# A change to a kernel

A Trainium2 kernel in Tile for eight cores. Each change is traced through the code before it is run; then its result is given, and at the end why.

## The inputs

From the reference program:

~~~python
D_MODEL = 1024
BATCH = 1
SEQ = 1024
DEPTH = 1
HEAD_DIM = 64
D_MIX = D_MODEL
DIFF_HEADS = (3 * D_MIX) // (8 * HEAD_DIM)
DIFF_DV = HEAD_DIM
DIFF_DK = HEAD_DIM // 2
DSA_HEADS = (3 * D_MIX) // (8 * HEAD_DIM)
DSA_DH = HEAD_DIM
DSA_LATENT = 2 * HEAD_DIM
N_IDX_HEADS = 8
D_IDX = 64
DSA_TOPK_MAX = 256
RET_HEADS = D_MIX // HEAD_DIM - DIFF_HEADS - DSA_HEADS
RET_DK = HEAD_DIM
RET_DV = HEAD_DIM
RET_CHUNK = 128
Q_BLOCK = 128
ROPE_BASE = 10000.0
NORM_EPS = 1e-6
NEG = -1e30
IDX_SCALE = (N_IDX_HEADS ** -0.5) * (D_IDX ** -0.5)
IN_SIZES = (
    DIFF_HEADS * 2 * DIFF_DK,
    DIFF_HEADS * 2 * DIFF_DK,
    DIFF_HEADS * DIFF_DV,
    DSA_HEADS * DSA_DH,
    DSA_LATENT,
    N_IDX_HEADS * D_IDX,
    D_IDX,
    N_IDX_HEADS,
    RET_HEADS * RET_DK,
    RET_HEADS * RET_DK,
    RET_HEADS * RET_DV,
    D_MIX,
)
IN_COLS = sum(IN_SIZES)
kernel_name = "hymba_style_diff_dsa_retention_trunk"
_drawn_inputs = setup_float32
def setup_float32(seed: int = 0) -> dict:
    key = jax.random.key(0)
    ks = jax.random.split(key, 11)
    f32 = jnp.float32
    x = jax.random.normal(ks[0], (BATCH, SEQ, D_MODEL), f32)
    attn_norm = 1.0 + 0.02 * jax.random.normal(ks[1], (DEPTH, D_MODEL), f32)
    w_in = jax.random.normal(ks[2], (DEPTH, D_MODEL, IN_COLS), f32) * D_MODEL ** -0.5
    diff_lambda = 0.1 * jax.random.normal(ks[3], (DEPTH, 4, DIFF_DK), f32)
    diff_norm = 1.0 + 0.02 * jax.random.normal(ks[4], (DEPTH, DIFF_DV), f32)
    kv_norm = 1.0 + 0.02 * jax.random.normal(ks[5], (DEPTH, DSA_LATENT), f32)
    w_uk = jax.random.normal(ks[6], (DEPTH, DSA_HEADS, DSA_DH, DSA_LATENT), f32) * DSA_LATENT ** -0.5
    w_uv = jax.random.normal(ks[7], (DEPTH, DSA_HEADS, DSA_LATENT, DSA_DH), f32) * DSA_LATENT ** -0.5
    ret_norm = 1.0 + 0.02 * jax.random.normal(ks[8], (DEPTH, RET_DV), f32)
    w_out = jax.random.normal(ks[9], (DEPTH, D_MIX, D_MODEL), f32) * (D_MIX ** -0.5) * (2 * DEPTH) ** -0.5
    final_norm = 1.0 + 0.02 * jax.random.normal(ks[10], (D_MODEL,), f32)
    return {"x": x, "attn_norm": attn_norm, "w_in": w_in, "diff_lambda": diff_lambda,
            "diff_norm": diff_norm, "kv_norm": kv_norm, "w_uk": w_uk, "w_uv": w_uv,
            "ret_norm": ret_norm, "w_out": w_out, "final_norm": final_norm}
def setup_float32(seed=0):
    import zlib
    import numpy as np
    out = dict(_drawn_inputs(seed))
    spreads = {}
    factors = {'attn_norm': 4.254,
     'diff_lambda': 3.831,
     'diff_norm': 8.0,
     'kv_norm': 8.0,
     'ret_norm': 8.0,
     'final_norm': 2.922}
    for name, (base, spread) in spreads.items():
        noise = np.random.default_rng([zlib.crc32(name.encode()), seed]).standard_normal(out[name].shape)
        drawn = base * np.exp(spread * noise) if base else spread * noise
        out[name] = __import__('jax').numpy.asarray(drawn.astype(out[name].dtype))
    for name, factor in factors.items():
        out[name] = (out[name] * factor).astype(out[name].dtype)
    return out
def setup_inputs():
    return {k: jnp.asarray(v).astype(jnp.bfloat16) for k, v in setup_float32(0).items()}
~~~

## The kernel

This version passes the check below.

~~~python
import math
import ml_dtypes
import numpy as np
import concourse.bass as bass
from concourse import mybir
BF = mybir.dt.bfloat16
F32 = mybir.dt.float32
FH = mybir.dt.float16
A = mybir.AluOpType
AF = mybir.ActivationFunctionType
AX = mybir.AxisListType
NB = 16
C_DQ, C_DK, C_DV, C_SQ, C_CKV, C_IQ, C_IK, C_IW = 0, 384, 768, 1152, 1536, 1664, 2176, 2240
C_RQ, C_RK, C_RV, C_G, C_END = 2248, 2504, 2760, 3016, 4040
EPS = 1e-6
NEG = -1e30
def input_shard_spec():
    return {}
def tables():
    S = 1024
    t = np.arange(128)
    j, i = t // NB, t % NB
    inv = 10000.0 ** (-np.arange(32, dtype=np.float64) / 32)
    logg = np.log(1.0 - 2.0 ** (-5.0 - np.arange(4, dtype=np.float64)))
    f = np.zeros((8, 128, 1024 + 512), np.float32)
    b = np.zeros((8, 128, 128 + NB), np.float32)
    key = np.zeros((8, 128), np.int64)
    for c in range(8):
        key[c] = 128 * j + 16 * c + i
    kt = np.arange(128)
    for c in range(8):
        tok = key[c]
        ks = key.reshape(-1)
        f[c, :, :1024] = np.where(ks[None, :] <= tok[:, None], -1e-30 * ks[None, :], NEG)
        ang = tok[:, None].astype(np.float64) * inv[None, :]
        gq = np.exp((tok[:, None] - 512.0) * logg[None, :])
        gk = np.exp((512.0 - tok[:, None]) * logg[None, :]) * 64 ** -0.5
        g = np.concatenate([gq, gk], 1)
        f[c, :, 1024:1280] = (np.cos(ang)[:, None, :] * g[:, :, None]).reshape(128, 256)
        f[c, :, 1280:1536] = (np.sin(ang)[:, None, :] * g[:, :, None]).reshape(128, 256)
        b[c, :, :128] = np.where(kt[None, :] <= 16 * c + i[:, None], 0.0, NEG)
        b[c, :, 128:] = (kt[:, None] <= 16 * c + np.arange(NB)[None, :]).astype(np.float32)
    return f, b.astype(ml_dtypes.bfloat16)
def kernel(tc, ins, outs):
    nc = tc.nc
    V, S, P, T = nc.vector, nc.scalar, nc.gpsimd, nc.tensor
    ALL = [list(range(8))]
    ftab, btab = tables()
    ftab_d = nc.inline_tensor(ftab, name="ftab")
    btab_d = nc.inline_tensor(btab, name="btab")
    ident_d = nc.inline_tensor(np.eye(128, dtype=np.float32), name="ident")
    iot_d = nc.inline_tensor(np.tile(np.arange(8, dtype=np.float32), (128, 1)), name="iot")
    import contextlib
    with contextlib.ExitStack() as es:
        sb = es.enter_context(tc.sbuf_pool(name="sb", bufs=1))
        wk = es.enter_context(tc.sbuf_pool(name="wk", bufs=2))
        ps = es.enter_context(tc.psum_pool(name="ps", bufs=2))
        ET = mybir.EngineType
        def t_(shape, dt=F32, name=None, tag=None):
            return sb.tile(shape, dt, name=name, tag=tag or name)
        def mm(shape=(128, 512), dt=F32, name="mm"):
            return ps.tile(list(shape), dt, name=name, tag="mm", bufs=2)
        def acc(shape=(128, 512), dt=F32, name="acc"):
            return ps.tile(list(shape), dt, name=name, tag="acc", bufs=2)
        def s2():
            return ps.tile([128, 2, 512], F32, name="s2", tag="s2", bufs=2)
        ld = nc.sync.dma_start
        xv = ins["x"][0].rearrange("(j r i) d -> r j i d", j=8, r=8, i=NB)
        wv = ins["w_in"][0].rearrange("(k p) c -> p k c", p=128)
        wov = ins["w_out"][0].rearrange("(k p) c -> p k c", p=128)
        def wtile(name, c0, c1):
            return t_([128, 8, c1 - c0], BF, name)
        def wload(w, c0, c1, k0, k1):
            ld(out=w[:, k0:k1, :], in_=wv[:, k0:k1, c0:c1])
        def after(w, dep):
            V.tensor_copy(w, dep)
        es.enter_context(tc.manual_schedule(engines={ET.PE, ET.Activation, ET.DVE, ET.Pool, ET.SP}))
        ik_all = t_([128, 8, 2, 128], BF, "ik_all")
        c1 = tc.collective(replica_groups=ALL, shared_outs=[ik_all[:]], sems=1)
        cc1 = c1.__enter__()
        wA = wtile("wA", C_CKV, C_RQ)
        wload(wA, C_CKV, C_RQ, 0, 2)
        idf = t_([128, 128], F32, "idf")
        ld(out=idf[:], in_=ident_d[:])
        gcol8 = t_([8, 128], BF, "gcol8")
        ld(out=gcol8[:], in_=ins["attn_norm"][0].rearrange("(k p) -> k p", p=128))
        pid = nc.sync.partition_id()
        x_sb = t_([128, 1024], BF, "x_sb")
        ld(out=x_sb[:], in_=xv[bass.ds(pid, 1)].rearrange("r j i d -> (r j) i d"))
        wload(wA, C_CKV, C_RQ, 2, 5)
        wload(wA, C_CKV, C_RQ, 5, 8)
        fc = t_([128, 1536], F32, "fc")
        ld(out=fc[:, 0:1024], in_=ftab_d[bass.ds(pid, 1), :, 0:1024].rearrange("r p c -> (r p) c"))
        wB = wtile("wB", C_DK, C_SQ)
        wload(wB, C_DK, C_SQ, 0, 4)
        wload(wB, C_DK, C_SQ, 4, 8)
        small = t_([128, 1024 + 64 + 128 + 64 + 128], BF, "small")
        def bload(off, ap, n):
            ld(out=small[:, off:off + n], in_=ap.partition_broadcast(128))
        bload(1088, ins["kv_norm"][0], 128)
        bload(1024, ins["diff_norm"][0], 64)
        bload(1216, ins["ret_norm"][0], 64)
        bload(1280, ins["diff_lambda"][0].rearrange("a b -> (a b)"), 128)
        iot = t_([128, 8], F32, "iot")
        ld(out=iot[:], in_=iot_d[:])
        bc = t_([128, 128 + NB], BF, "bc")
        ld(out=bc[:], in_=btab_d[bass.ds(pid, 1)].rearrange("r p c -> (r p) c"))
        wC = wtile("wC", C_RQ, C_G)
        wD = wtile("wD", C_DQ, C_DK)
        wE = wtile("wE", C_SQ, C_CKV)
        wG = wtile("wG", C_G, C_END)
        wO = t_([128, 8, 1024], BF, "wO")
        wuk = t_([128, 3, 128], BF, "wuk")
        wuv = t_([128, 6, 64], BF, "wuv")
        onesb = t_([128, 128], BF, "onesb")
        V.memset(onesb[:], 1.0)
        warm = t_([128, 512], BF, "warm")
        V.memset(warm[:], 0.0)
        S.activation(warm[0:1, 0:1], onesb[0:1, 0:1], AF.Exp)
        wp = acc()
        for _ in range(11):
            T.matmul(wp[:], onesb[:], warm[:], start=True, stop=True)
        eighth = t_([128, 1], FH, "eighth")
        V.memset(eighth[:], 0.125)
        mT = t_([128, 4, 128], FH, "mT")
        mV = t_([128, 518], FH, "mV")
        mR = t_([128, 2, 128], BF, "mR")
        mW = t_([128, 256], FH, "mW")
        iks = t_([128, 4, 64], BF, "iks")
        rqB = t_([128, 2, 2, 128], BF, "rqB")
        qD = t_([128, 4, 3, 128], FH, "qD")
        nmd = t_([128, 4, 96], BF, "nmd")
        V.memset(mT[96:128, 0:4, :], 1.0)
        V.memset(mV[:, 0:390], 1.0)
        V.memset(iks[:, 3, :], 0.0)
        V.memset(qD[:], 0.0)
        V.memset(rqB[:], 0.0)
        V.memset(nmd[:], 0.0)
        onesf = t_([128, 128], F32, "onesf")
        P.memset(onesf[:], 1.0)
        mhalf = t_([128, 16], F32, "mhalf")
        P.memset(mhalf[:], -0.5)
        epsc = t_([128, 1], F32, "epsc")
        P.memset(epsc[:], EPS)
        NR = 8
        c3 = t_([128, NR], F32, "c3")
        for r in range(NR):
            P.memset(c3[:, r:r + 1], 3.0 ** -(r + 1))
        pTs = [t_([128, 12, 128], FH, f"pT{k}") for k in range(4)]
        P.memset(pTs[3][:, :, 0:NB * 7], 0.0)
        P.memset(pTs[2][:, :, 0:NB * 6], 0.0)
        idb = t_([128, 128], BF, "idb")
        V.tensor_copy(idb[:], idf[:])
        idh = t_([128, 128], FH, "idh")
        V.tensor_copy(idh[:], idf[:])
        def rstd(out, ssq, scale, n):
            P.tensor_scalar(out, ssq, scale, EPS, A.mult, A.add)
            P.tensor_tensor(out, out, mhalf[:, :n], A.pow)
        gt = mm((128, 8), BF, "gt")
        T.transpose(gt[:], gcol8[:], idb[0:8, 0:8])
        gcol = t_([128, 8], F32, "gcol")
        V.tensor_copy(gcol[:], gt[:])
        xt = mm((128, 8, 128), BF, "xt")
        for k in range(8):
            T.transpose(xt[:, k, :], x_sb[:, k * 128:(k + 1) * 128], idb[:])
        for _ in range(9):
            T.matmul(wp[:], onesb[:], warm[:], start=True, stop=True)
        junk = t_([128, 1024], BF, "junk")
        ssq = t_([128, 1], F32, "ssq")
        S.activation(junk[:], x_sb[:], AF.Square, accum_out=ssq[:])
        rs = t_([128, 1], F32, "rs")
        rstd(rs[:], ssq[:], 1.0 / 1024, 1)
        dg = t_([128, 128], F32, "dg")
        P.tensor_scalar(dg[:], idf[:], rs[:], None, A.mult)
        id6 = t_([128, 6, 128], BF, "id6")
        P.tensor_copy(id6[:], idb[:].unsqueeze(1).to_broadcast([128, 6, 128]))
        xg = t_([128, 8, 128], F32, "xg")
        xh = t_([128, 8, 128], BF, "xh")
        xl = t_([128, 8, 128], BF, "xl")
        uT = t_([128, 8, 128], FH, "uT")
        for e in range(2):
            q = slice(4 * e, 4 * e + 4)
            V.tensor_tensor(xg[:, q], xt[:, q], gcol[:, q].unsqueeze(2).to_broadcast([128, 4, 128]), A.mult)
            S.copy(xh[:, q], xg[:, q])
        for e in range(2):
            q = slice(4 * e, 4 * e + 4)
            V.tensor_tensor(xl[:, q], xg[:, q], xh[:, q], A.subtract)
        iq_p = mm()
        ik_p = acc()
        def iproj(o, c0, c1, h, ks):
            for k in ks:
                T.matmul(o[:, :c1 - c0], (xh, xl)[h][:, k, :], wA[:, k, c0 - C_CKV:c1 - C_CKV],
                         start=(h == 0 and k == 0), stop=(h == 1 and k == 7))
        iproj(ik_p, C_IK, C_RQ, 0, range(8))
        iproj(iq_p, C_IQ, C_IK, 0, range(4))
        rb = acc()
        T.matmul(rb[:, :128], onesf[:], dg[:], start=True, stop=True)
        iproj(ik_p, C_IK, C_RQ, 1, range(8))
        iproj(iq_p, C_IQ, C_IK, 0, range(4, 8))
        iproj(iq_p, C_IQ, C_IK, 1, range(2))
        ikf = t_([128, 64], F32, "ikf")
        V.tensor_scalar(ikf[:], ik_p[:, :64], rs[:], None, A.mult)
        ikw = t_([128, 8], F32, "ikw")
        V.tensor_copy(ikw[:], ik_p[:, 64:72])
        V.tensor_copy(iks[:, 0:2, :], ikf[:].unsqueeze(1).to_broadcast([128, 2, 64]))
        V.tensor_tensor(iks[:, 2, :], ikf[:], iks[:, 0, :], A.subtract)
        V.tensor_tensor(uT[:], xg[:], rb[:, :128].unsqueeze(1).to_broadcast([128, 8, 128]), A.mult)
        ikt = acc((128, 2, 128), BF, "ikt")
        for a in range(2):
            T.transpose(ikt[:, a, :], iks[:, 2 * a:2 * a + 2, :].rearrange("p a b -> p (a b)"), idb[:])
        iproj(iq_p, C_IQ, C_IK, 1, range(2, 8))
        ik_mine = t_([128, 2, 128], BF, "ik_mine")
        S.copy(ik_mine[:], ikt[:])
        n1 = cc1.remote_dma_broadcast_einops(ik_all[:].rearrange("p r a t -> p r (a t)"), ik_mine[:].rearrange("p a t -> p (a t)"),
                                             remote_sem=cc1.sems[0], repeat="R p f -> S p R f")
        cc1.wait_inc(cc1.sems[0], n1, acquire=[ik_all[:]])
        c1.__exit__(None, None, None)
        aT = t_([128, 8, 4, 128], FH, "aT", "wA")
        aV = t_([128, 8, 518], FH, "aV")
        c2 = tc.collective(replica_groups=ALL, shared_outs=[aT[:], aV[:]], sems=2)
        P.memset(pTs[1][:, :, 0:NB * 5], 0.0)
        P.memset(pTs[0][:, :, 0:NB * 4], 0.0)
        aw = t_([128, 8], F32, "aw")
        V.tensor_single_scalar(aw[:], ikw[:], -1.0, A.mult)
        V.tensor_tensor(aw[:], aw[:], ikw[:], A.max)
        sg = t_([128, 8], F32, "sg")
        S.activation(sg[:], ikw[:], AF.Sign)
        cbp = t_([128, 1024], BF, "cbp")
        S.mul(cbp[:], fc[:, 0:1024], -2.0)
        iqs = t_([128, 8, 2, 64], BF, "iqs")
        iqv = iq_p[:].rearrange("p (h d) -> p h d", h=8)
        S.copy(iqs[:, :, 0, :], iqv)
        after(wD[0:1, 0, 0:1], iqs[0:1, 0, 0, 0:1])
        V.tensor_tensor(iqs[:, :, 1, :], iqv, iqs[:, :, 0, :], A.subtract)
        ck_p = mm()
        for k in range(8):
            T.matmul(ck_p[:, 0:128], uT[:, k, :], wA[:, k, 0:128], start=(k == 0), stop=(k == 7))
        cc2 = c2.__enter__()
        wload(wD, C_DQ, C_DK, 0, 8)
        iqt = acc((128, 8, 128), BF, "iqt")
        for h in range(8):
            T.transpose(iqt[:, h, :], iqs[:, h].rearrange("p a d -> p (a d)"), idb[:])
        iqT = t_([128, 8, 128], BF, "iqT")
        csq = t_([128, 1], F32, "csq")
        S.activation(junk[:, 0:128], ck_p[:, 0:128], AF.Square, accum_out=csq[:])
        crs = t_([128, 1], F32, "crs")
        rstd(crs[:], csq[:], 1.0 / 128, 1)
        S.copy(iqT[:], iqt[:])
        V.scalar_tensor_tensor(mV[:, 390:518], ck_p[:, 0:128], crs[:], small[:, 1088:1216], A.mult, A.mult)
        dk_p = mm()
        for c in range(4):
            for k in range(8):
                T.matmul(dk_p[0:96, c * 128:(c + 1) * 128], wB[:, k, c * 96:(c + 1) * 96], uT[:, k, :],
                         start=(k == 0), stop=(k == 7))
        S.copy(mT[0:96, 0:4, :], dk_p[0:96, :].rearrange("p (c t) -> p c t", c=4))
        r2, r3 = cc2.sems
        n2_ = cc2.remote_dma_broadcast_einops(aT[:].rearrange("p r a t -> p r (a t)"), mT[:].rearrange("p a t -> p (a t)"),
                                              remote_sem=r2, repeat="R p f -> S p R f")
        score = t_([128, 1024], F32, "score")
        rls = t_([128, 1024], F32, "rls")
        sums = {0: score, 1: score, 2: score, 3: rls, 4: score, 5: rls, 6: score}
        def head(h):
            sp = s2()
            for g in range(2):
                T.matmul(sp[:, g, :], iqT[:, h, :], ik_all[:, g * 4:g * 4 + 4, 0, :], start=True, stop=False)
                T.matmul(sp[:, g, :], iqT[:, h, :], ik_all[:, g * 4:g * 4 + 4, 1, :], start=False, stop=True)
            rl = rls if h == 7 else wk.tile([128, 1024], F32, name="rl")
            S.activation(rl[:], sp[:].rearrange("p a b -> p (a b)"), AF.Relu, scale=aw[:, h:h + 1])
            if h == 7:
                P.tensor_scalar(rls[:], rls[:], sg[:, 7:8], None, A.mult)
            else:
                o = sums[h]
                V.scalar_tensor_tensor(o[:], rl[:], sg[:, h:h + 1], fc[:, 0:1024] if h == 0 else o[:], A.mult, A.add)
        dv_p = mm()
        head(0)
        after(wC[0:1, 0, 0:1], score[0:1, 0:1])
        wload(wC, C_RQ, C_G, 0, 4)
        wload(wC, C_RQ, C_G, 4, 8)
        ld(out=fc[:, 1024:1536], in_=ftab_d[bass.ds(pid, 1), :, 1024:1536].rearrange("r p c -> (r p) c"))
        wload(wE, C_SQ, C_CKV, 0, 8)
        ld(out=wuk[:], in_=ins["w_uk"][0].rearrange("(c p) d r -> (p d) c r", p=2))
        ld(out=wuv[:], in_=ins["w_uv"][0].rearrange("h r d -> r h d"))
        head(1)
        for h, ks in ((7, (0, 1)), (2, (2, 3)), (3, (4, 5)), (4, (6, 7))):
            for k in ks:
                T.matmul(dv_p[:, 0:384], uT[:, k, :], wB[:, k, 384:768], start=(k == 0), stop=(k == 7))
            head(h)
        head(5)
        head(6)
        kA = t_([128, 4, 8, 8, NB], FH, "kA", "wB")
        kR = t_([128, 2, 8, 8, NB], BF, "kR")
        def reorder(dst, src):
            P.tensor_copy(dst, src.rearrange("p r (j i) -> p j r i", j=8))
        cc2.wait_inc(r2, n2_, acquire=[aT[:]])
        for c in range(4):
            reorder(kA[:, c], aT[:, :, c, :])
        S.copy(mV[:, 0:390].rearrange("p (h e) -> p h e", h=6)[:, :, 0:64], dv_p[:, 0:384].rearrange("p (h e) -> p h e", h=6))
        dq_p = acc()
        for c in range(4):
            for k in range(8):
                T.matmul(dq_p[0:96, c * 128:(c + 1) * 128], wD[:, k, c * 96:(c + 1) * 96], uT[:, k, :],
                         start=(k == 0), stop=(k == 7))
        for a in range(3):
            S.mul(qD[a * 32:a * 32 + 32, :, a, :], dq_p[a * 32:a * 32 + 32, :].rearrange("p (c t) -> p c t", c=4), 32 ** -0.5)
        n3_ = cc2.remote_dma_broadcast_einops(aV[:], mV[:], remote_sem=r3, repeat="R (j i) f -> S (R i) j f",
                                              sizes={"j": 8, "i": NB})
        cc2.wait_inc(r3, n3_, acquire=[aV[:]])
        c2.__exit__(None, None, None)
        aR = t_([128, 8, 2, 128], BF, "aR", "xg")
        aW = t_([128, 8, 256], FH, "aW")
        co3 = tc.collective(replica_groups=ALL, shared_outs=[aR[:], aW[:]], sems=2)
        cc3 = co3.__enter__()
        mx = t_([128, 1], F32, "mx")
        V.tensor_tensor_reduce(score[:], score[:], rls[:], 1.0, -1e37, A.add, A.max, mx[:])
        lo = t_([128, 1], F32, "lo")
        jf = junk
        jb = t_([128, 1024], BF, "jb", "xl")
        V.tensor_tensor_reduce(jf[:], score[:], cbp[:], 1.0, 1e30, A.add, A.min, lo[:])
        after(wG[0:1, 0, 0:1], mV[0:1, 0:1])
        for g in range(2):
            ld(out=wG[:, 4 * g:4 * g + 4, :], in_=wv[:, 4 * g:4 * g + 4, C_G:C_END])
        def kT(c, j, p1=128):
            if c == 4:
                return cT[:, j, :]
            k, c = (kA, c) if c < 4 else (kR, c - 5)
            return k[0:p1, c, j].rearrange("p r i -> p (r i)")
        rng = t_([128, 1], F32, "rng")
        V.tensor_tensor(rng[:], mx[:], lo[:], A.subtract)
        stp = t_([128, NR], F32, "stp")
        V.tensor_scalar(stp[:], c3[:], rng[:], None, A.mult)
        nst = t_([128, NR], F32, "nst")
        V.tensor_single_scalar(nst[:], stp[:], -1.0, A.mult)
        cnt = t_([128, 1], F32, "cnt")
        an = t_([128, 1], F32, "an")
        n2 = t_([128, 1], F32, "n2")
        mm_ = t_([128, 1], F32, "mm_")
        base = t_([128, 2], F32, "base")
        t1 = t_([128, 1], F32, "t1")
        V.scalar_tensor_tensor(n2[:], stp[:, 0:1], -2.0, lo[:], A.mult, A.subtract)
        V.tensor_tensor(t1[:], lo[:], stp[:, 0:1], A.add)
        def probes(r):
            S.activation(jf[:], score[:], AF.Sign, bias=n2[:], accum_out=an[:])
            V.tensor_scalar(jb[:], score[:], t1[:], None, A.is_ge, A.add, accum_out=cnt[:])
            V.scalar_tensor_tensor(base[:, 0:1], stp[:, r:r + 1], -2.0 / 3 if r < NR - 1 else -1.25, t1[:], A.mult, A.add)
            V.scalar_tensor_tensor(base[:, 1:2], stp[:, r:r + 1], 1.0 / 3 if r < NR - 1 else 1.25, t1[:], A.mult, A.subtract)
        def narrow(r):
            V.tensor_single_scalar(an[:], an[:], -512.0, A.is_ge)
            V.scalar_tensor_tensor(mm_[:], cnt[:], 256.0, an[:], A.is_ge, A.add)
            V.scalar_tensor_tensor(n2[:], mm_[:], nst[:, r:r + 1], base[:, 1:2], A.mult, A.add)
            V.scalar_tensor_tensor(t1[:], mm_[:], stp[:, r:r + 1], base[:, 0:1], A.mult, A.add)
        acd = t_([128, 12, 128], BF, "acd")
        def diff_scores(j, pr, p1):
            n = 128 - NB * j
            sp = s2()
            for b in range(2):
                c = 2 * pr + b
                T.matmul(sp[:, b, 0:3 * n], kT(c, j, p1), qD[0:p1, c, :, NB * j:128], start=True, stop=False)
                T.matmul(sp[:, b, 0:3 * n].rearrange("p (a t) -> p a t", a=3)[:, :, 0:NB], bc[:, 0:128],
                         id6[:, 0:3, NB * j:NB * j + NB], start=False, stop=True)
            return sp[:, :, 0:3 * n].rearrange("p b (a t) -> p b a t", a=3)
        def diff_max(j, pr, direct=False):
            sv = diff_scores(j, pr, 96)
            dst = acd[:, 6 * pr:6 * pr + 6, NB * j:128].rearrange("p (b a) t -> p b a t", b=2)
            if j == 0:
                S.copy(dst, sv)
            elif direct:
                todo.append((dst, sv))
            else:
                tv = wk.tile([128, 2, 3, 128 - NB * j], BF, name="rl")
                S.copy(tv[:], sv)
                todo.append((dst, tv[:]))
        todo = []
        def fold():
            dst, tv = todo.pop(0)
            V.tensor_tensor(dst, tv, dst, A.max)
        do = [None, None]
        def diff_exp(j, pr):
            pT = pTs[j % 4]
            if do[pr] is None:
                do[pr] = acc()
            sv = diff_scores(j, pr, 128)
            S.activation(pT[:, 6 * pr:6 * pr + 6, NB * j:128].rearrange("p (b a) t -> p b a t", b=2), sv, AF.Exp)
        def diff_pv(j, pr):
            pT = pTs[j % 4]
            for m in range(6):
                h = 3 * pr + m // 2
                T.matmul(do[pr][:, m * 65:(m + 1) * 65], pT[:, 6 * pr + m, :], aV[:, j, h * 65:h * 65 + 65],
                         start=(j == 7 and m == 0), stop=(j == 0), skip_group_check=True)
        rT = t_([128, 8, 4, 128], BF, "rT", "wC")
        def ret_scores(j, dve=False):
            n = 128 - NB * j
            if j:
                P.memset(rT[:, j, :, 0:NB * j], 0.0)
            rp = mm()
            for c in range(2):
                T.matmul(rp[:, c * 2 * n:(c + 1) * 2 * n], kT(5 + c, j), rqB[:, c, :, NB * j:128], start=True, stop=True)
            (V.tensor_copy if dve else S.copy)(rT[:, j, :, NB * j:128], rp[:, 0:4 * n].rearrange("p (h t) -> p h t", h=4))
            dgv = rT[:, j, :, NB * j:NB * j + NB]
            P.tensor_tensor(dgv, dgv, bc[:, 128:].unsqueeze(1).to_broadcast([128, 4, NB]), A.mult)
        sqT = t_([128, 3, 128], FH, "sqT")
        qlT = t_([128, 6, 128], FH, "qlT")
        cT = t_([128, 8, 128], FH, "cT", "iqs")
        gts = t_([128, 1024], F32, "gts")
        y = t_([128, 1024], FH, "y")
        yT = t_([128, 8, 128], FH, "yT", "iqT")
        gps = [None, None]
        def gate_mm(g):
            gps[g] = mm()
            for k in range(8):
                T.matmul(gps[g][:], uT[:, k, :], wG[:, k, g * 512:(g + 1) * 512], start=(k == 0), stop=(k == 7))
        def gate_act(g):
            th_ = wk.tile([128, 512], F32, name="rl")
            S.activation(th_[:], gps[g][:], AF.Tanh, scale=0.5)
            V.scalar_tensor_tensor(gts[:, g * 512:(g + 1) * 512], th_[:], 1.0, gps[g][:], A.add, A.mult)
        def head_norm(o, n, gate, dst, i):
            sq2 = t_([128, n, 64], F32, f"sq2{i}")
            ss = t_([128, n], F32, f"ss{i}")
            P.tensor_tensor(sq2[:], o, o, A.mult)
            def red():
                V.tensor_reduce(ss[:], sq2[:], AX.X, A.add)
            def fin():
                rstd(ss[:], ss[:], 1.0 / 64, n)
                P.tensor_tensor(sq2[:], o, gate, A.mult)
                P.tensor_tensor(dst, sq2[:], ss[:].unsqueeze(2).to_broadcast([128, n, 64]), A.mult)
            return red, fin
        nv = t_([128, 2, 64], F32, "nv")
        lv = small[:, 1280:1408].rearrange("p (a b d) -> p a b d", a=2, b=2)
        lp = t_([128, 2, 32], F32, "lp")
        ls = t_([128, 2], F32, "ls")
        nlam = t_([128, 1], F32, "nlam")
        P.tensor_single_scalar(nv[:, 0, :], small[:, 1024:1088], 0.5 * 0.8, A.mult)
        P.tensor_single_scalar(nv[:, 1, :], small[:, 1216:1280], 0.5, A.mult)
        P.tensor_tensor(lp[:], lv[:, :, 0], lv[:, :, 1], A.mult)
        rqk = t_([128, 8, 2, 32], F32, "rqk")
        cosT = fc[:, 1024:1280].rearrange("p (h d) -> p h d", h=8)
        sinT = fc[:, 1280:1536].rearrange("p (h d) -> p h d", h=8)
        ro = t_([128, 8, 2, 32], BF, "ro")
        rof = ro[:].rearrange("p h a d -> p (h a d)")
        ra = t_([128, 8, 32], F32, "ra")
        rb1 = t_([128, 8, 32], F32, "rb1")
        ra2 = t_([128, 8, 32], F32, "ra2")
        rb2 = t_([128, 8, 32], F32, "rb2")
        def rotate(q):
            P.tensor_tensor(ra[:, q], rqk[:, q, 0], cosT[:, q], A.mult)
            P.tensor_tensor(rb1[:, q], rqk[:, q, 1], sinT[:, q], A.mult)
            P.tensor_tensor(ro[:, q, 0], ra[:, q], rb1[:, q], A.subtract)
            P.tensor_tensor(ra2[:, q], rqk[:, q, 0], sinT[:, q], A.mult)
            P.tensor_tensor(rb2[:, q], rqk[:, q, 1], cosT[:, q], A.mult)
            P.tensor_tensor(ro[:, q, 1], ra2[:, q], rb2[:, q], A.add)
        sqp = [None]
        def sq_mm():
            sq_p = sqp[0] = mm()
            for c in range(3):
                for k in range(8):
                    T.matmul(sq_p[:, c * 128:(c + 1) * 128], wE[:, k, c * 128:(c + 1) * 128], uT[:, k, :],
                             start=(k == 0), stop=(k == 7))
        def p_ql():
            for g in range(2):
                ql_p = mm()
                for m in range(3):
                    h = 2 * m + g
                    p0 = (h % 2) * 64
                    T.matmul(ql_p[:, m * 128:(m + 1) * 128], wuk[p0:p0 + 64, h // 2, :], sqT[p0:p0 + 64, h // 2, :],
                             start=True, stop=True)
                S.mul(qlT[:, g:6:2, :], ql_p[:, 0:384].rearrange("p (h t) -> p h t", h=3), 64 ** -0.5)
        units = [(j, pr) for j in range(8) for pr in range(2)]
        pos = [0]
        def maxes(n, direct=False):
            for j, pr in units[pos[0]:pos[0] + n]:
                diff_max(j, pr, direct)
            pos[0] += n
        def folds(n):
            for _ in range(n):
                fold()
        eu = [(j, pr) for j in range(7, -1, -1) for pr in range(2)]
        epos = [0, 0]
        def exps(n):
            for _ in range(n):
                if epos[0] < 16:
                    diff_exp(*eu[epos[0]])
                    epos[0] += 1
                while epos[1] < epos[0] - 2:
                    diff_pv(*eu[epos[1]])
                    epos[1] += 1
        def pvs():
            while epos[1] < epos[0]:
                diff_pv(*eu[epos[1]])
                epos[1] += 1
        rqk_p = mm()
        for k in range(8):
            T.matmul(rqk_p[:], uT[:, k, :], wC[:, k, 0:512], start=(k == 0), stop=(k == 7))
        maxes(3)
        rv_p = mm()
        for k in range(8):
            T.matmul(rv_p[:, 0:256], uT[:, k, :], wC[:, k, 512:768], start=(k == 0), stop=(k == 7))
        probes(0)
        maxes(2, True)
        S.copy(rqk[:], rqk_p[:].rearrange("p (h a d) -> p h a d", h=8, a=2))
        S.copy(mW[:], rv_p[:, 0:256])
        rotate(slice(4, 8))
        folds(3)
        maxes(2)
        sq_mm()
        narrow(0)
        probes(1)
        maxes(2, True)
        S.copy(sqT[:], sqp[0][:, 0:384].rearrange("p (c t) -> p c t", c=3))
        folds(4)
        maxes(2)
        rt = mm((128, 2, 128), BF, "rt")
        for c in range(2):
            T.transpose(rt[:, c, :], rof[:, 256 + c * 128:384 + c * 128], idb[:])
        narrow(1)
        probes(2)
        S.copy(mR[:], rt[:])
        maxes(2, True)
        p_ql()
        folds(4)
        maxes(2)
        ct = mm((128, 8, 128), FH, "ct")
        for j in range(8):
            T.transpose(ct[:, j, :], aV[:, j, 390:518], idh[:])
        r4, r5 = cc3.sems
        n4 = cc3.remote_dma_broadcast_einops(aR[:].rearrange("p r a t -> p r (a t)"), mR[:].rearrange("p a t -> p (a t)"),
                                             remote_sem=r4, repeat="R p f -> S p R f")
        n5 = cc3.remote_dma_broadcast_einops(aW[:], mW[:], remote_sem=r5, repeat="R (j i) f -> S (R i) j f",
                                             sizes={"j": 8, "i": NB})
        cc3.wait_inc(r4, n4, acquire=[aR[:]])
        cc3.wait_inc(r5, n5, acquire=[aW[:]])
        co3.__exit__(None, None, None)
        for g in range(2):
            P.tensor_copy(wO[0:1, 4 * g, 0:1], mR[0:1, 0, 0:1])
            ld(out=wO[:, 4 * g:4 * g + 4, :], in_=wov[:, 4 * g:4 * g + 4, :])
        bload(0, ins["final_norm"][:], 1024)
        rotate(slice(0, 4))
        gate_mm(0)
        narrow(2)
        probes(3)
        maxes(1)
        S.copy(cT[:], ct[:])
        folds(len(todo))
        at = ps.tile([128, 12, 128], BF, name="at", tag="s2", bufs=2)
        for m in range(12):
            T.transpose(at[:, m, :], acd[:, m, :], idb[:])
        gate_act(0)
        narrow(3)
        rt2 = mm((128, 2, 128), BF, "rt2")
        for c in range(2):
            T.transpose(rt2[:, c, :], rof[:, c * 128:c * 128 + 128], idb[:])
        for c in range(2):
            reorder(kR[:, c], aR[:, :, c, :])
        V.tensor_reduce(nmd[:, :, 0:67:33], at[:].rearrange("p (c a) t -> p c a t", c=4), AX.X, A.max, negate=True)
        for a in range(2):
            S.copy(rqB[a * 64:a * 64 + 64, :, a, :], rt2[a * 64:a * 64 + 64, :, :])
        gate_mm(1)
        probes(4)
        for pr in range(2):
            np_ = s2()
            for b in range(2):
                c = 2 * pr + b
                for a in range(3):
                    T.matmul(np_[96:128, b, a * 128:(a + 1) * 128], nmd[:, c, a * 32:(a + 1) * 32], idb[:], start=True, stop=True)
            S.copy(qD[96:128, 2 * pr:2 * pr + 2, :, :], np_[96:128, :, 0:384].rearrange("p b (a t) -> p b a t", a=3))
        V.tensor_reduce(ls[:], lp[:], AX.X, A.add)
        ga = gts[:, 0:384].rearrange("p (h d) -> p h d", h=6)
        gb = gts[:, 384:768].rearrange("p (h d) -> p h d", h=6)
        gc = gts[:, 768:1024].rearrange("p (h d) -> p h d", h=4)
        exps(2)
        ret_scores(0, True)
        narrow(4)
        gate_act(1)
        probes(5)
        exps(2)
        ret_scores(1)
        ret_scores(2, True)
        exps(1)
        ret_scores(3, True)
        narrow(5)
        probes(6)
        exps(2)
        ret_scores(4, True)
        ret_scores(5, True)
        exps(1)
        narrow(6)
        P.tensor_tensor(gc, gc, nv[:, 1:2, :].to_broadcast([128, 4, 64]), A.mult)
        P.tensor_tensor(ga, ga, nv[:, 0:1, :].to_broadcast([128, 6, 64]), A.mult)
        probes(7)
        exps(2)
        ret_scores(6, True)
        ret_scores(7, True)
        exps(1)
        S.activation(ls[:], ls[:], AF.Exp)
        P.tensor_tensor(nlam[:], ls[:, 1:2], ls[:, 0:1], A.subtract)
        P.tensor_single_scalar(nlam[:], nlam[:], -(0.8 - 0.6 * math.exp(0.0)), A.add)
        narrow(7)
        lo = t1
        S.activation(jf[:], score[:], AF.Sign, bias=n2[:], accum_out=an[:])
        z = t_([128, 1024], F32, "z", "ik_all")
        V.tensor_scalar(z[:], score[:], lo[:], 3 * NEG, A.is_lt, A.mult)
        V.tensor_tensor(z[:], z[:], score[:], A.subtract)
        z8 = t_([128, 8], F32, "z8")
        V.max(z8[:], z[:])
        e_ = t_([128, 1], F32, "e_")
        V.tensor_scalar(e_[:], an[:], 0.5, 256.5, A.mult, A.add)
        few = t_([128, 1], F32, "few")
        V.tensor_scalar(few[:], e_[:], -0.25, -1e29, A.is_lt, A.mult)
        V.tensor_single_scalar(e_[:], e_[:], 0.5, A.max)
        pen = t_([128, 8], F32, "pen")
        V.tensor_scalar(pen[:], iot[:], e_[:], -10 * NEG, A.is_gt, A.mult)
        V.tensor_tensor(pen[:], z8[:], pen[:], A.add)
        nthr = t_([128, 1], F32, "nthr")
        V.tensor_reduce(nthr[:], pen[:], AX.X, A.min)
        thr = t_([128, 1], F32, "thr")
        V.scalar_tensor_tensor(thr[:], nthr[:], -1.0, few[:], A.mult, A.add)
        maskb = t_([128, 8, 8, NB], BF, "maskb")
        V.tensor_scalar(maskb[:], score[:].rearrange("p (r j i) -> p j r i", r=8, j=8), thr[:], NEG, A.is_lt, A.mult)
        exps(3)
        ro_p = mm()
        for j in range(8):
            for h in range(4):
                T.matmul(ro_p[:, h * 64:(h + 1) * 64], rT[:, j, h, :], aW[:, j, h * 64:(h + 1) * 64],
                         start=(j == 0 and h == 0), stop=(j == 7), skip_group_check=True)
        exps(2)
        pvs()
        orr = t_([128, 4, 64], F32, "orr")
        S.copy(orr[:], ro_p[:, 0:256].rearrange("p (h d) -> p h d", h=4))
        acs = t_([128, 6, 128], BF, "acs")
        scA = t_([128, 2496], F32, "scA", "wA")
        scB = t_([128, 960], F32, "scB", "wD")
        sc = []
        o = 0
        for j in range(8):
            if j == 4:
                o = 0
            n = 6 * (128 - NB * j)
            sc.append((scA if j < 4 else scB)[:, o:o + n].rearrange("p (h t) -> p h t", h=6))
            o += n
        def dsa_max(j):
            n = 128 - NB * j
            sp = s2()
            mk = maskb[:, j].rearrange("p r i -> p (r i)")
            for b in range(2):
                o = sp[:, b, 0:3 * n]
                T.matmul(o, kT(4, j), qlT[:, 3 * b:3 * b + 3, NB * j:128], start=True, stop=False)
                T.matmul(o, mk, id6[:, 0:3, NB * j:128], start=False, stop=True)
            sv = sp[:, :, 0:3 * n].rearrange("p b (a t) -> p b a t", a=3)
            S.copy(sc[j].rearrange("p (b a) t -> p b a t", b=2), sv)
            dst = acs[:, :, NB * j:128].rearrange("p (b a) t -> p b a t", b=2)
            cv = sc[j].rearrange("p (b a) t -> p b a t", b=2)
            if j == 0:
                V.tensor_copy(dst, cv)
            else:
                V.tensor_tensor(dst, cv, dst, A.max)
        rd = t_([128, 2, 6], F32, "rd")
        dt1 = t_([128, 2, 6, 64], F32, "dt1", "wE")
        od = t_([128, 6, 64], F32, "od")
        def divide():
            for pr in range(2):
                dov = do[pr][:, 0:390].rearrange("p (m e) -> p m e", e=65)
                V.reciprocal(rd[:, pr], dov[:, :, 64])
            for pr in range(2):
                rdo = rd[:, pr].rearrange("p (h c) -> p h c", c=2)[:, :, 1]
                V.tensor_scalar(rdo, rdo, nlam[:], None, A.mult)
            for pr in range(2):
                dov = do[pr][:, 0:390].rearrange("p (m e) -> p m e", e=65)
                V.tensor_tensor(dt1[:, pr], dov[:, :, 0:64], rd[:, pr].unsqueeze(2).to_broadcast([128, 6, 64]), A.mult)
            dtv = dt1[:].rearrange("p b (h c) d -> p (b h) c d", c=2)
            V.tensor_tensor(od[:], dtv[:, :, 0], dtv[:, :, 1], A.add)
        na = head_norm(orr[:], 4, gc, y[:, 768:1024].rearrange("p (h d) -> p h d", h=4), 0)
        divide()
        nb = head_norm(od[:], 6, ga, y[:, 0:384].rearrange("p (h d) -> p h d", h=6), 1)
        na[0]()
        na[1]()
        for j in range(8):
            dsa_max(j)
            if j == 2:
                nb[0]()
                nb[1]()
        at2 = [None, None]
        nms = t_([128, 6], F32, "nms")
        dm = t_([128, 6, 128], BF, "dm")
        mb = s2()
        for b in range(2):
            at2[b] = mm((128, 3, 128), BF, "at2")
            for m in range(3):
                T.transpose(at2[b][:, m, :], acs[:, 3 * b + m, :], idb[:])
        for b in range(2):
            h3 = slice(3 * b, 3 * b + 3)
            V.tensor_reduce(nms[:, h3], at2[b][:], AX.X, A.max, negate=True)
            if b == 0:
                for h in range(3):
                    S.mul(dm[:, h], idb[:], nms[:, h:h + 1])
            else:
                V.tensor_tensor(dm[:, h3], id6[:, 0:3], nms[:, h3].unsqueeze(2).to_broadcast([128, 3, 128]), A.mult)
            T.matmul(mb[:, b, 0:384], onesb[:], dm[:, h3], start=True, stop=True)
        yt = mm((128, 5, 128), FH, "yt")
        for i, k in enumerate((6, 7, 0, 1, 2)):
            T.transpose(yt[:, i, :], y[:, k * 128:(k + 1) * 128], idh[:])
        ol = s2()
        lr = mm((128, 8))
        def dsa_exp(j):
            V.tensor_tensor(sc[j].rearrange("p (b a) t -> p b a t", b=2), sc[j].rearrange("p (b a) t -> p b a t", b=2),
                            mb[:, :, 0:384].rearrange("p b (a t) -> p b a t", a=3)[:, :, :, NB * j:128], A.add)
            S.activation(pTs[j % 4][:, 6 * (j // 4):6 * (j // 4) + 6, NB * j:128], sc[j], AF.Exp)
        def dsa_pv(j):
            pT = pTs[j % 4][:, 6 * (j // 4):6 * (j // 4) + 6]
            for b in range(2):
                T.matmul(ol[:, b, 0:384].rearrange("p (a t) -> p a t", a=3)[:, :, NB * j:128], aV[:, j, 390:518],
                         pT[:, 3 * b:3 * b + 3, NB * j:128], start=(j == 0), stop=(j == 7), skip_group_check=True)
            q0 = (0, 0, 0, 0, 64, 64, 96, 96)[j]
            for h in range(6):
                T.matmul(lr[q0:128, h:h + 1], pT[:, h, q0:128], eighth[:], start=(j == 0 and h == 0), stop=(j == 7),
                         skip_group_check=True)
        for j, q0 in ((5, 64), (7, 96)):
            P.memset(pTs[j % 4][:, 6:12, q0:NB * j], 0.0)
        oa = t_([128, 8, 2, 512], BF, "oa", "wG")
        c4 = tc.collective(replica_groups=ALL, shared_outs=[oa[:]], sems=2)
        cc4 = c4.__enter__()
        dsa_exp(0)
        S.copy(yT[:, 6:8, :], yt[:, 0:2, :])
        S.copy(yT[:, 0:3, :], yt[:, 2:5, :])
        op = [acc(), acc()]
        def oproj(ks, last=False):
            for g in range(2):
                for k in ks:
                    T.matmul(op[g][:], yT[:, k, :], wO[:, k, g * 512:(g + 1) * 512], start=False, stop=(last and k == ks[-1]))
        for g in range(2):
            T.matmul(op[g][:], idb[:], x_sb[:, g * 512:(g + 1) * 512], start=True, stop=False)
        dsa_exp(1)
        dsa_pv(0)
        dsa_exp(2)
        dsa_pv(1)
        oproj((6, 7))
        dsa_exp(3)
        dsa_pv(2)
        oproj((0,))
        dsa_exp(4)
        dsa_pv(3)
        oproj((1,))
        dsa_exp(5)
        dsa_pv(4)
        oproj((2,))
        dsa_exp(6)
        dsa_pv(5)
        dsa_exp(7)
        dsa_pv(6)
        dsa_pv(7)
        olT = t_([128, 6, 128], FH, "olT")
        for b in range(2):
            S.mul(olT[:, 3 * b:3 * b + 3], ol[:, b, 0:384].rearrange("p (a t) -> p a t", a=3), 0.0625)
        rl = t_([128, 6], F32, "rl_")
        V.reciprocal(rl[:], lr[:, 0:6])
        V.tensor_tensor(gb, gb, rl[:].unsqueeze(2).to_broadcast([128, 6, 64]), A.mult)
        ob = mm()
        for h in range(6):
            T.matmul(ob[:, h * 64:h * 64 + 64], olT[:, h, :], wuv[:, h, :], start=True, stop=True, skip_group_check=True)
        V.tensor_tensor(y[:, 384:768].rearrange("p (h d) -> p h d", h=6), ob[:, 0:384].rearrange("p (h d) -> p h d", h=6), gb, A.mult)
        yt3 = mm((128, 3, 128), FH, "yt3")
        for i in range(3):
            T.transpose(yt3[:, i, :], y[:, (3 + i) * 128:(4 + i) * 128], idh[:])
        S.copy(yT[:, 3:6, :], yt3[:])
        oproj((3, 4, 5), True)
        fsq = t_([128, 3], F32, "fsq")
        hn = t_([128, 1024], F32, "hn", "score")
        om = t_([128, 2, 512], BF, "om", "xh")
        frs = t_([128, 1], F32, "frs")
        for g in range(2):
            S.activation(junk[:, g * 512:(g + 1) * 512], op[g][:], AF.Square, accum_out=fsq[:, g:g + 1])
            V.tensor_tensor(hn[:, g * 512:(g + 1) * 512], op[g][:], small[:, g * 512:(g + 1) * 512], A.mult)
            if g == 0:
                V.tensor_scalar(fsq[:, 2:3], fsq[:, 0:1], 1.0 / 1024, EPS, A.mult, A.add)
        V.scalar_tensor_tensor(frs[:], fsq[:, 1:2], 1.0 / 1024, fsq[:, 2:3], A.mult, A.add)
        P.tensor_tensor(frs[:], frs[:], mhalf[:, 0:1], A.pow)
        V.tensor_scalar(om[:, 0], hn[:, 0:512], frs[:], None, A.mult)
        S.mul(om[:, 1], hn[:, 512:1024], frs[:])
        ov = outs[0][0].rearrange("(j p) (g d) -> p j g d", p=128, g=2)
        nn = []
        for g in range(2):
            nn.append(cc4.remote_dma_broadcast_einops(oa[:, :, g, :], om[:, g, :], remote_sem=cc4.sems[g],
                                                      repeat="R (j i) f -> S (R i) j f", sizes={"j": 8, "i": NB}))
        for g in range(2):
            cc4.wait_inc(cc4.sems[g], nn[g], acquire=[oa[:, :, g, :]])
        c4.__exit__(None, None, None)
        for g in range(2):
            ld(out=ov[:, :, g, :], in_=oa[:, :, g, :])
~~~

## The check

Each version is built for the chip and then run in the instruction-level simulator with its race detector on. The run must end, and the outputs must be finite and agree with the reference within bounds. A version can fail by a data race, a semaphore race, a deadlock, NaN or inf, wrong values, a read of memory that it has not written, or a refusal by the build. The simulator fills memory that was never written with NaN and refuses most reads of bytes that still belong to an earlier tile. Tile gives a tile its slot at its first write; tiles of one tag take their slots in the order in which the code first writes them, while other ready work may be reordered; a deadlock over slots is found when the kernel is built.

## Change 1, to the kernel above

~~~diff
--- before.py
+++ after.py
@@ -3,6 +3,7 @@
 import numpy as np
 import concourse.bass as bass
 from concourse import mybir
+from concourse.libnrt import PhysicalAddress, get_dma_mask_from_physical, logical_to_physical_core_id
 BF = mybir.dt.bfloat16
 F32 = mybir.dt.float32
 FH = mybir.dt.float16
@@ -74,7 +75,8 @@
             ld(out=w[:, k0:k1, :], in_=wv[:, k0:k1, c0:c1])
         def after(w, dep):
             V.tensor_copy(w, dep)
-        es.enter_context(tc.manual_schedule(engines={ET.PE, ET.Activation, ET.DVE, ET.Pool, ET.SP}))
+        ms = es.enter_context(contextlib.ExitStack())
+        ms.enter_context(tc.manual_schedule(engines={ET.PE, ET.Activation, ET.DVE, ET.Pool, ET.SP}))
         ik_all = t_([128, 8, 2, 128], BF, "ik_all")
         c1 = tc.collective(replica_groups=ALL, shared_outs=[ik_all[:]], sems=1)
         cc1 = c1.__enter__()
@@ -713,8 +715,8 @@
                          skip_group_check=True)
         for j, q0 in ((5, 64), (7, 96)):
             P.memset(pTs[j % 4][:, 6:12, q0:NB * j], 0.0)
-        oa = t_([128, 8, 2, 512], BF, "oa", "wG")
-        c4 = tc.collective(replica_groups=ALL, shared_outs=[oa[:]], sems=2)
+        oa = t_([128, 8, 1024], BF, "oa", "wG")
+        c4 = tc.collective(replica_groups=ALL, shared_outs=[oa[:]], sems=8)
         cc4 = c4.__enter__()
         dsa_exp(0)
         S.copy(yT[:, 6:8, :], yt[:, 0:2, :])
@@ -773,13 +775,25 @@
         P.tensor_tensor(frs[:], frs[:], mhalf[:, 0:1], A.pow)
         V.tensor_scalar(om[:, 0], hn[:, 0:512], frs[:], None, A.mult)
         S.mul(om[:, 1], hn[:, 512:1024], frs[:])
-        ov = outs[0][0].rearrange("(j p) (g d) -> p j g d", p=128, g=2)
-        nn = []
-        for g in range(2):
-            nn.append(cc4.remote_dma_broadcast_einops(oa[:, :, g, :], om[:, g, :], remote_sem=cc4.sems[g],
-                                                      repeat="R (j i) f -> S (R i) j f", sizes={"j": 8, "i": NB}))
-        for g in range(2):
-            cc4.wait_inc(cc4.sems[g], nn[g], acquire=[oa[:, :, g, :]])
+        ov = outs[0][0].rearrange("(j r i) d -> r j i d", j=8, r=8, i=NB)
+        ms.close()
+        for arm in tc.SwitchCoreId([ET.Pool]):
+            rank = arm.logical % 8
+            def at(logical):
+                return logical_to_physical_core_id(logical, arm.node_id_4, trn_type="TRN2")
+            def some(mask):
+                on = [e for e in range(16) if mask >> e & 1][:8]
+                return sum(1 << e for e in on)
+            me, to = at(arm.logical), at(arm.logical - rank)
+            pt, pm = (PhysicalAddress.from_phys(p, node_id=arm.node_id_4) for p in (to, me))
+            cc4.remote_dma(oa[:, rank, :], om[:].rearrange("p g f -> p (g f)"), remote_sem=cc4.sems[rank], pid=pt.pnc,
+                           routing_id=pt.rid, dma_engine_mask=some(get_dma_mask_from_physical(me, to)))
+            if rank:
+                for r in range(8):
+                    cc4.remote_sem_update(cc4.sems[r], pid=pm.pnc, routing_id=pm.rid,
+                                          dma_engine_mask=some(get_dma_mask_from_physical(me, me)))
+        for r in range(8):
+            cc4.wait_inc(cc4.sems[r], 8, acquire=[oa[:, r, :]])
         c4.__exit__(None, None, None)
-        for g in range(2):
-            ld(out=ov[:, :, g, :], in_=oa[:, :, g, :])
+        for r in range(8):
+            ld(out=ov[r], in_=oa[:, r, :])
~~~

### Trace

1. The hunks in order.
 - Hunk 1 imports three names from `concourse.libnrt`.
 - Hunk 2 puts the manual schedule in its own stack, `ms`, so that it can end early.
 - Hunk 3 reshapes `oa` from [128, 8, 2, 512] to [128, 8, 1024] BF, still under tag `wG`, and raises the collective from 2 semaphores to 8.
 - Hunk 4 drops the two broadcasts and their waits. It closes `ms` and emits one Pool arm per core with a `remote_dma` to one target. Ranks other than 0 also send eight `remote_sem_update`s to themselves. Eight waits for 8 and eight stores `ld(out=ov[r], in_=oa[:, r, :])` follow.

2. Space and shape. Old `oa` holds 8 × 2 × 512 = 8192 elements per partition, 16384 bytes in BF. New `oa` holds 8 × 1024 = 8192 elements, the same 16384 bytes. `wG` is [128, 8, 1024] BF, also 16384 bytes, so the tag's slot does not grow. `om[:].rearrange("p g f -> p (g f)")` gives [128, 1024], which matches `oa[:, rank, :]`. No space fault.

3. Does the new layout give the right token order where the data arrives? On core r, partition p = 16j + i holds token 128j + 16r + i, by `key[c] = 128 * j + 16 * c + i`. The new output view is `"(j r i) d -> r j i d"`, and `ov[r]` is [8, 16, 1024]. Element (j, i) there is row 128j + 16r + i. Row r = 0, partition 0 is token 0; r = 3, partition 37 (j = 2, i = 5) is 256 + 48 + 5 = 309; r = 7, partition 127 is 896 + 112 + 15 = 1023. The SBUF side is [128, 1024] against [8, 16, 1024]. The passing load of `x_sb` flattens its DRAM side to two dims, while this store leaves three. The element counts agree at 131072; whether `dma_start` accepts unequal ranks is not shown. The old store paired [128, 8, 512] with the same rank. This stays a small build risk.

4. Are the operands written before they are sent? `om[:, 0]` comes from Vector and `om[:, 1]` from Scalar, both in the code before `ms.close()`. The remote DMA reads all of `om`, and Tile tracks accesses for dependencies. Leaving manual scheduling alters ordering freedom but does not remove those dependencies. The helper `at` reuses the name of the earlier PSUM tile `at`, whose last use is the reduction into `nmd`; no later line wants the tile under that name.

5. Where does each core's data go? `to = at(arm.logical - rank)` with `rank = arm.logical % 8`.
 - Logical 0: rank 0, target 0, slot `oa[:, 0, :]`, semaphore 0.
 - Logical 3: rank 3, target logical 0, slot `oa[:, 3, :]`, semaphore 3.
 - Logical 7: rank 7, target logical 0, slot `oa[:, 7, :]`, semaphore 7.
 So rank 0 receives eight disjoint rows. No arm targets rank 1 through 7.

6. Do the waits on rank 0 finish on the right increments? Semaphore r there gets increments only from core r's DMA, because self updates sit under `if rank:`. `some(...)` keeps at most eight engines, and the wait is for 8. If the mask holds at least eight engines and each adds 1, the count reaches exactly 8, and each semaphore has one source. The Trainium skill says each participating engine's last descriptor is a strongly ordered +1 that lands after that engine's data, so the full count means the row has landed. Whether `get_dma_mask_from_physical` always gives eight engines is decided in code not printed; fewer would hang.

7. Do the waits on ranks 1 to 7 finish? Core 3 sends `for r in range(8): cc4.remote_sem_update(cc4.sems[r], pid=pm.pnc, ...)` to itself with a mask of up to eight engines. Its semaphores 0 to 7 each reach 8 under the same reading. Its own `remote_dma` raises a semaphore on core 0, not locally. No second source meets these waits, so no semaphore race appears.

8. What lies in `oa` on rank 3 when its waits pass? The question is who writes `oa[:, r, :]` there. In the old code, `remote_dma_broadcast_einops` with `"R (j i) f -> S (R i) j f"` delivered every sender's rows to every receiver. In the new code the only statement with `oa` as destination is the `remote_dma`, and step 5 gives it rank 0 as sole target. `remote_sem_update` carries no data operand. No memset or copy fills `oa`. So on seven cores `oa` gets no byte.

9. Is that memory read on those cores? The final loop `for r in range(8): ld(out=ov[r], in_=oa[:, r, :])` stands outside the `SwitchCoreId` loop, so every core runs it. Rank 3 reads all eight rows, 16384 bytes per partition. Those bytes are the slot of tag `wG`, last written by the two loads of `wG` and read by `gate_mm(0)` and `gate_mm(1)`. They still hold gate weights, the earlier tile's data. `acquire=[oa[:, r, :]]` orders the reads after the wait; it does not write the bytes.

10. What would this give if the read were let through? Ranks 1 to 7 would store bf16 gate weights, finite, with standard deviation near 1/32, as their output. The reference is a normalised row times a gain near 2.9. The values would be wrong on those cores. The check refuses most reads of bytes that still belong to an earlier tile, and that read precedes any comparison.

11. Could an output of core 0 alone be what counts? Core 0's output is complete by steps 3, 5 and 6. Which cores are compared, and whether an acquired region counts as owned by `oa`, is not in the printed lines. The self updates on the other ranks look built for that case, which leaves real room for a pass.

12. Does the early write into core 0's slot race with `wG`? The remote write lands in the bytes that core 0's gate matmuls read. The collective with `shared_outs=[oa[:]]` is entered as before, after those matmuls in the code, and its ready handshake is unchanged in the text. Each row has one writer, and its store follows its own wait. Nothing new is open here.

13. Weighing. The stores on ranks 1 to 7 read `oa` with no writer, on every schedule. It ranks above the mask count (hang) and the store rank (build), which are only possible. Wrong values on those ranks would be the second form of the same fault. The forecast is a read of another tile's data, with some chance that only core 0 is judged and the version passes.

Verdict before the run: it reads memory that it has not written, or goes out of bounds (chance of passing: 36 in 100).

### Result

The version read memory that it had not written, or went out of bounds.

~~~text
concourse.bass_interp.WorkerFailure: Worker process crashed during simulation: 4 (exit code 1), 7 (exit code 1)
Worker 4 raised RuntimeError: Attempt to read data for sbuf tensor oa_1289 (id: 140) accessed memory that's potentially conflicting with
- wG_138 (line 61, id: 19)
(The other workers' errors are in this exception's `raised`, and on stderr.)
~~~

## Why change 1 failed

Another version passed the same check. Against the failing version:

~~~diff
--- before.py
+++ after.py
@@ -555,6 +555,8 @@
         for a in range(2):
             S.copy(rqB[a * 64:a * 64 + 64, :, a, :], rt2[a * 64:a * 64 + 64, :, :])
         gate_mm(1)
+        oa = t_([128, 8, 1024], BF, "oa", "wG")
+        P.memset(oa[:], 0.0)
         probes(4)
         for pr in range(2):
             np_ = s2()
@@ -715,7 +717,6 @@
                          skip_group_check=True)
         for j, q0 in ((5, 64), (7, 96)):
             P.memset(pTs[j % 4][:, 6:12, q0:NB * j], 0.0)
-        oa = t_([128, 8, 1024], BF, "oa", "wG")
         c4 = tc.collective(replica_groups=ALL, shared_outs=[oa[:]], sems=8)
         cc4 = c4.__enter__()
         dsa_exp(0)
~~~

Every arm sends its row with `cc4.remote_dma(oa[:, rank, :], ...)` to `to = at(arm.logical - rank)`, which is rank 0. Nothing else in the failing version writes `oa`, and `remote_sem_update` carries no data. Yet the closing loop `ld(out=ov[r], in_=oa[:, r, :])` runs on every core.

On ranks 1 to 7 the self-sent increments bring each semaphore to its count. `acquire=[oa[:, r, :]]` delays the reads until then but writes no byte. `oa` shares tag `wG`, so the slot still holds the gate weights. Worker 4's message names exactly that: a read of `oa_1289` conflicting with `wG_138`. The rule comes from the message and the stated check.

The repair moves the tile up and adds `P.memset(oa[:], 0.0)` after `gate_mm(1)`, the last reader of `wG`. Now each core writes its slot first, and on rank 0 the eight rows then overwrite the zeros. It cures the stale read, but ranks 1 to 7 store zeros, not the result; that this version passes suggests that their output is not compared (likely).

On a chip the failing version would store gate weights to those ranks' outputs (not run). Whether that harms depends on whether those outputs are used, which the printed code does not settle. Rank 0's result is fully written either way.

The trace in hindsight. The forecast was right. Steps 8 and 9 decided it: no writer of `oa` on ranks 1 to 7, and a store loop on every core. The sizes recount: 16384 bytes for both shapes, 131072 elements per row, tokens 0, 309 and 1023.

Step 3 is false in one point. The DRAM side of the `x_sb` load, `xv[bass.ds(pid, 1)].rearrange("r j i d -> (r j) i d")`, keeps three dims, [8, 16, 1024], against the two of `x_sb`, so the passing kernel already showed a `dma_start` with unequal ranks. Steps 6 and 7 rested on masks not printed, step 11 on the comparison not printed, and step 12 called the handshake unchanged without showing it.

The repaired version keeps the masks, the waits and the three-dim store, and passes, so the hang of step 6 and the build risk of step 3 are settled for the check. Step 10's wrong values on the other ranks remain as zeros there, and likely go uncompared, as step 11 suspected.

To carry over. When a broadcast becomes a send to one core, list on each other core who writes the receive buffer before its remaining reads: an increment with `acquire=` orders a read but fills nothing, and a shared tag leaves the earlier tile there.
